# Matmul operands moved from bf16 to float32r: weight tiles, a new VectorE widening copy of transposed x, and resized pools

A Trainium2 kernel in Tile, reviewed for correctness before it was run.

## The reference

~~~python
import numpy as np
def setup_inputs():
    batch, m, k, n = 16, 512, 1024, 768
    return {
        "x": np.random.randn(batch, m, k).astype(np.float32),
        "w1": np.random.randn(k, n).astype(np.float32),
        "w2": np.random.randn(k, n).astype(np.float32),
    }
def reference(x: np.ndarray, w1: np.ndarray, w2: np.ndarray) -> np.ndarray:
    y1 = np.matmul(x, w1)
    y2 = np.matmul(x, w2)
    return (np.tanh(y1) * y2).astype(np.float32)
import numpy as _np_drawn
_drawn = setup_inputs
def setup_inputs():
    _np_drawn.random.seed(238801550)
    return _drawn()
~~~

## The kernel before

This version passed the check below.

~~~python
from contextlib import ExitStack
import concourse.bass as bass
import concourse.tile as tile
from concourse import mybir
from concourse._compat import with_exitstack
ACT = mybir.ActivationFunctionType
ALU = mybir.AluOpType
@with_exitstack
def kernel_body(
    ctx: ExitStack,
    tc: tile.TileContext,
    x: bass.AP,
    w1: bass.AP,
    w2: bass.AP,
    out: bass.AP,
):
    nc = tc.nc
    P = 128
    B, M, K = x.shape
    _, N = w1.shape
    BM = B * M
    KO = K // P
    MT = BM // P
    HALF = 256
    NC = N // HALF
    HEAD = 4
    AHEAD = 6
    bf16 = mybir.dt.bfloat16
    f32 = mybir.dt.float32
    xf = x.flatten_outer_dims().rearrange("(mt p) k -> mt p k", p=P)
    of = out.flatten_outer_dims().rearrange("(mt p) n -> mt p n", p=P)
    w1r = w1.rearrange("(ko ki) n -> ki ko n", ki=P)
    w2r = w2.rearrange("(ko ki) n -> ki ko n", ki=P)
    wpool = ctx.enter_context(tc.tile_pool(name="wpool", bufs=1))
    xpool = ctx.enter_context(tc.tile_pool(name="xpool", bufs=AHEAD + 2))
    xtpool = ctx.enter_context(tc.tile_pool(name="xtpool", bufs=AHEAD + 2))
    pspool = ctx.enter_context(tc.tile_pool(name="ps", bufs=8, space=bass.MemoryType.PSUM))
    tpool = ctx.enter_context(tc.tile_pool(name="tpool", bufs=4))
    opool = ctx.enter_context(tc.tile_pool(name="opool", bufs=4))
    w_b = [wpool.tile([P, NC, 2, HALF], bf16, name=f"w_b{k}") for k in range(KO)]
    pin = tc.keep_in_program_order
    xts = {}
    def load_w(k, c0, c1):
        for h, src in ((0, w1r), (1, w2r)):
            pin(nc.gpsimd.dma_start(
                w_b[k][:, c0:c1, h, :],
                src[:, k, c0 * HALF:c1 * HALF].rearrange("p (c j) -> p c j", j=HALF)))
    def load_x(mt):
        x_b = xpool.tile([P, K], bf16, tag="x_b", name="x_b")
        pin(nc.gpsimd.dma_start(x_b, xf[mt]))
        xT = xtpool.tile([P, KO, P], bf16, tag="xT", name="xT")
        pin(nc.sync.dma_start_transpose(xT, x_b))
        xts[mt] = xT
    def finish(mt, c, ps, o):
        t1 = tpool.tile([P, HALF], f32, tag="t1", name="t1")
        pin(nc.scalar.activation(t1, ps[:, :HALF], ACT.Tanh))
        pin(nc.vector.tensor_tensor(o[:, c * HALF:(c + 1) * HALF], t1, ps[:, HALF:], ALU.mult))
    def new_o():
        return opool.tile([P, N], f32, tag="o", name="o")
    def store(mt, o):
        pin(nc.sync.dma_start(of[mt], o))
    def mm(ps, mt, k, c):
        pin(nc.tensor.matmul(ps, xts[mt][:, k, :], w_b[k][:, c, :, :].rearrange("p h j -> p (h j)"),
                             start=k == 0, stop=k == KO - 1))
    def bank():
        return pspool.tile([P, 2 * HALF], f32, tag="ps", name="ps")
    load_x(0)
    load_w(0, 0, 2)
    load_x(1)
    load_w(1, 0, 2)
    load_x(2)
    load_w(2, 0, 2)
    load_x(3)
    for k in range(3, KO):
        load_w(k, 0, 2)
    for k in range(KO):
        load_w(k, 2, NC)
    for mt in range(HEAD, HEAD + AHEAD):
        load_x(mt)
    head = {(mt, c): bank() for mt in range(HEAD) for c in range(2)}
    for k in range(KO):
        for mt in range(HEAD):
            for c in range(2):
                mm(head[mt, c], mt, k, c)
    outs = [new_o() for _ in range(HEAD)]
    for mt in range(HEAD):
        for c in range(2):
            finish(mt, c, head[mt, c], outs[mt])
    for mt in range(HEAD):
        ps = bank()
        for k in range(KO):
            mm(ps, mt, k, 2)
        finish(mt, 2, ps, outs[mt])
        store(mt, outs[mt])
    for mt in range(HEAD, MT):
        if mt + AHEAD < MT:
            load_x(mt + AHEAD)
        o = new_o()
        for c in range(NC):
            ps = bank()
            for k in range(KO):
                mm(ps, mt, k, c)
            finish(mt, c, ps, o)
        store(mt, o)
_INS = ['x', 'w1', 'w2']
_OUTS = [((16, 512, 768), 'float32')]
def kernel(**inputs):
    import numpy as _np
    import concourse.bacc as _bacc
    import concourse.tile as _tile
    from concourse import mybir as _mybir
    from concourse.bass_utils import run_bass_kernel_spmd as _run
    nc = _bacc.Bacc("TRN2", target_bir_lowering=False, num_devices=1)
    arrays, args = {}, []
    for name in _INS:
        a = _np.ascontiguousarray(inputs[name])
        if a.dtype.kind in "iu":
            a = a.astype(_np.int64)
        arrays[f"in_{name}_dram"] = a
        args.append(nc.dram_tensor(f"in_{name}_dram", a.shape, _mybir.dt.from_np(a.dtype), kind="ExternalInput").ap())
    for i, (shape, dtype) in enumerate(_OUTS):
        dt = _mybir.dt.from_np(_np.dtype(dtype))
        args.append(nc.dram_tensor(f"out_{i}_dram", shape, dt, kind="ExternalOutput").ap())
    with _tile.TileContext(nc) as tc:
        kernel_body(tc, *args)
    r = _run(nc, [arrays], core_ids=[0])
    got = tuple(r.results[0][f"out_{i}_dram"] for i in range(len(_OUTS)))
    return got[0]
~~~

## The change

The kernel computes tanh(x·w1)·(x·w2) with the weights resident in SBUF and x streamed in 128-row tiles. The change keeps the weights in float32r instead of bf16, so that they lose less precision on loading. x is still loaded as bf16 and transposed by DMA, because the crossbar transpose takes 2-byte data, and VectorE then widens each transposed tile into a float32r tile for TensorE. The x pools are resized to AHEAD + 1 slots, the number of x tiles live in the steady loop, and tpool drops from four slots to three.

~~~diff
--- before.py
+++ after.py
@@ -25,20 +25,22 @@
     NC = N // HALF
     HEAD = 4
     AHEAD = 6
     bf16 = mybir.dt.bfloat16
+    f32r = mybir.dt.float32r
     f32 = mybir.dt.float32
     xf = x.flatten_outer_dims().rearrange("(mt p) k -> mt p k", p=P)
     of = out.flatten_outer_dims().rearrange("(mt p) n -> mt p n", p=P)
     w1r = w1.rearrange("(ko ki) n -> ki ko n", ki=P)
     w2r = w2.rearrange("(ko ki) n -> ki ko n", ki=P)
     wpool = ctx.enter_context(tc.tile_pool(name="wpool", bufs=1))
-    xpool = ctx.enter_context(tc.tile_pool(name="xpool", bufs=AHEAD + 2))
-    xtpool = ctx.enter_context(tc.tile_pool(name="xtpool", bufs=AHEAD + 2))
+    xpool = ctx.enter_context(tc.tile_pool(name="xpool", bufs=AHEAD + 1))
+    xtpool = ctx.enter_context(tc.tile_pool(name="xtpool", bufs=AHEAD + 1))
+    xrpool = ctx.enter_context(tc.tile_pool(name="xrpool", bufs=AHEAD + 1))
     pspool = ctx.enter_context(tc.tile_pool(name="ps", bufs=8, space=bass.MemoryType.PSUM))
-    tpool = ctx.enter_context(tc.tile_pool(name="tpool", bufs=4))
+    tpool = ctx.enter_context(tc.tile_pool(name="tpool", bufs=3))
     opool = ctx.enter_context(tc.tile_pool(name="opool", bufs=4))
-    w_b = [wpool.tile([P, NC, 2, HALF], bf16, name=f"w_b{k}") for k in range(KO)]
+    w_b = [wpool.tile([P, NC, 2, HALF], f32r, name=f"w_b{k}") for k in range(KO)]
     pin = tc.keep_in_program_order
     xts = {}
     def load_w(k, c0, c1):
         for h, src in ((0, w1r), (1, w2r)):
@@ -49,9 +51,11 @@
         x_b = xpool.tile([P, K], bf16, tag="x_b", name="x_b")
         pin(nc.gpsimd.dma_start(x_b, xf[mt]))
         xT = xtpool.tile([P, KO, P], bf16, tag="xT", name="xT")
         pin(nc.sync.dma_start_transpose(xT, x_b))
-        xts[mt] = xT
+        xR = xrpool.tile([P, KO, P], f32r, tag="xR", name="xR")
+        pin(nc.vector.tensor_copy(xR, xT))
+        xts[mt] = xR
     def finish(mt, c, ps, o):
         t1 = tpool.tile([P, HALF], f32, tag="t1", name="t1")
         pin(nc.scalar.activation(t1, ps[:, :HALF], ACT.Tanh))
         pin(nc.vector.tensor_tensor(o[:, c * HALF:(c + 1) * HALF], t1, ps[:, HALF:], ALU.mult))
~~~

## The check

The check is the build for the chip, then a run in the instruction-level simulator with its race detector on. The run must end, and the outputs must be finite and agree with the reference within bounds. The ways it can end:

A. it passes
B. a data race: two accesses to the same memory (SBUF, PSUM or DRAM) that nothing orders, a PSUM bank conflict among them
C. a semaphore race: a wait that different increments can meet, or an increment or clear that is not ordered with a wait and can change what the wait sees
D. deadlock or hang: instructions wait on each other for ever, whether the build finds the cycle, the simulator stops, or the run times out
E. NaN or inf turns up in an output or on the way
F. wrong values: finite, but they differ from the reference by more than the check allows
G. a read of memory that was never written or still holds another tile's data, or an access out of bounds
H. the build refuses the kernel: no space, an operand or instruction that the hardware rules do not allow, or a check of the builder such as low-precision accumulation
I. the chip stops the program with an error

## The review, before the run

**Space.** Bytes per partition:
- Weights: 8 × 6144 = 49152.
- x_b: 7 × 2048 = 14336, and xT the same.
- xR: 7 × 4096 = 28672.
- t1: 3 × 1024 = 3072.
- o: 4 × 3072 = 12288.

The total is about 119 KiB, which fits. PSUM is eight tiles of 2 KiB, so all eight banks are used.

**Dtypes.** The weight DMA from f32 to float32r counts as a cast. It is issued from `nc.gpsimd`, the queue on which the Trainium skill ("DMA: Bandwidth & Descriptors") allows casts. The transpose still moves bf16 from the sync queue. Both matmul operands are float32r, and the output is 512 fp32 columns, one bank. The copy has equal shapes `[P, KO, P]` on both sides. No refusal is visible.

**Numerics and initialisation.** x is rounded to bf16 as before and the weights are more precise, so the error should not grow. Each weight slice is loaded before its use, with chunks 0–1 first and chunk 2 next. Each group opens with `start=k == 0` in its own bank.

**Races.** Tile tracks every access to these tiles. x_b is released after its transpose, and xT now after the copy. All transposes share one queue.

**Steady loop.** At trip mt, `load_x(mt + AHEAD)` needs the xR slot of tile mt−1. That tile's matmuls precede its last `finish`, which precedes this copy on VectorE. Seven slots are enough here.

**Prologue, the place that deserves the least trust.** `load_x` runs for tiles 0–3 and then for `range(HEAD, HEAD + AHEAD)`, tiles 4–9. That makes ten calls before the first `finish`. Each one now issues `pin(nc.vector.tensor_copy(xR, xT))`. The multiply in `finish` is also pinned on VectorE. VectorE's pinned order is therefore copy 0 to copy 9, then the multiply of (0,0).

xR has seven slots, so copies 0–6 fill them. Copy 7 needs the slot of xR 0, and the chain runs as follows:
1. xR 0 is read by the head matmuls for c = 0 and 1, and again by `mm(ps, mt, k, 2)` in the later loop. It is free only after the c = 2 group of mt 0.
2. That group writes a ninth PSUM tile. The head dictionary `for mt in range(HEAD) for c in range(2)` already holds 4 × 2 = 8 banks of `bufs=8`.
3. The first bank is free only after both readers in `finish(0, 0)`: the tanh on ScalarE and `nc.vector.tensor_tensor(...)` on VectorE.
4. That multiply is pinned behind copies 7, 8 and 9.

Copy 7 thus waits for the matmul, the matmul for the bank, the bank for the multiply, and the multiply for copy 7. The cycle is closed and does not depend on timing. Returning to eight slots would only move it to copy 8; this order needs ten.

The old kernel also made ten loads with eight slots, but the instruction that waited was the DMA transpose on sync. Nothing on sync helps to free a PSUM bank: the pinned stores come later, and the four outs have four slots. TensorE, ScalarE and VectorE could proceed and free xT 0. The new copy moves the wait for the matmul operand's slot onto VectorE, which is itself the consumer of PSUM.

The one escape would be a loose meaning of `pin`. If it let a ready multiply overtake a blocked copy, the kernel would run. It cannot mean one order across all engines, because the old version would then have stalled on transpose 8. Order per engine fits both the name and the old pass. Slot allocation is resolved during the build, so the cycle should appear there.

Chances: A 8%, B 1%, C 1%, D 84%, E 0.5%, F 1%, G 0.5%, H 3.5%, I 0.5%.

Forecast: D.

## The result

The version deadlocked.

~~~text
DeadlockException: Deadlock detected!
Tile ps_276 (needed by I-277, InstMatmult from kernel.py::67) is waiting for a slot of tag 'ps' (without tag= or offset=, a tile's tag is its name) of pool 'ps' (bufs=8); all of that tag's slots are held by ps_176, ps_177, ps_178, ps_179, ps_180, ps_181, ps_182, ps_183.
Tile t1_261 (needed by I-262, InstActivation from kernel.py::60) is waiting for a slot of tag 't1' (without tag= or offset=, a tile's tag is its name) of pool 'tpool' (bufs=3); all of that tag's slots are held by t1_252, t1_255, t1_258.
Tile xR_162 (needed by I-163, InstTensorCopy from kernel.py::56) is waiting for a slot of tag 'xR' (without tag= or offset=, a tile's tag is its name) of pool 'xrpool' (bufs=7); all of that tag's slots are held by xR_104, xR_112, xR_144, xR_150, xR_156, xR_88, xR_96.
Tile x_b_636 (needed by I-637, InstDMACopy from kernel.py::52) is waiting for a slot of tag 'x_b' (without tag= or offset=, a tile's tag is its name) of pool 'xpool' (bufs=7); all of that tag's slots are held by x_b_328, x_b_372, x_b_416, x_b_460, x_b_504, x_b_548, x_b_592.
If the tiles on a line above must be live at the same time, raise bufs= for their tag or give some of them another tag.
  line 128, in kernel: with _tile.TileContext(nc) as tc:
~~~

## The repair

A later version passed the same check. Against the failing version:

~~~diff
--- before.py
+++ after.py
@@ -24,7 +24,7 @@
     HALF = 256
     NC = N // HALF
     HEAD = 4
-    AHEAD = 6
+    AHEAD = 3
     bf16 = mybir.dt.bfloat16
     f32r = mybir.dt.float32r
     f32 = mybir.dt.float32
@@ -33,9 +33,9 @@
     w1r = w1.rearrange("(ko ki) n -> ki ko n", ki=P)
     w2r = w2.rearrange("(ko ki) n -> ki ko n", ki=P)
     wpool = ctx.enter_context(tc.tile_pool(name="wpool", bufs=1))
-    xpool = ctx.enter_context(tc.tile_pool(name="xpool", bufs=AHEAD + 1))
-    xtpool = ctx.enter_context(tc.tile_pool(name="xtpool", bufs=AHEAD + 1))
-    xrpool = ctx.enter_context(tc.tile_pool(name="xrpool", bufs=AHEAD + 1))
+    xpool = ctx.enter_context(tc.tile_pool(name="xpool", bufs=HEAD + AHEAD))
+    xtpool = ctx.enter_context(tc.tile_pool(name="xtpool", bufs=HEAD + AHEAD))
+    xrpool = ctx.enter_context(tc.tile_pool(name="xrpool", bufs=HEAD + AHEAD))
     pspool = ctx.enter_context(tc.tile_pool(name="ps", bufs=8, space=bass.MemoryType.PSUM))
     tpool = ctx.enter_context(tc.tile_pool(name="tpool", bufs=3))
     opool = ctx.enter_context(tc.tile_pool(name="opool", bufs=4))
~~~

## Which parts matter

Each of these was run through the same check:

- only the part of the repair at lines 27 to 27 (from `AHEAD = 6`) of the failing version: deadlocked, as before
- only the part of the repair at lines 36 to 38 (from `xpool = ctx.enter_context(tc.tile_pool(name="xpool", bufs=AHEAD + 1))`) of the failing version: passed the check

## Why

**The fault.** Three code facts combine.

- The xR pool has too few slots for the prologue: `xrpool = ctx.enter_context(tc.tile_pool(name="xrpool", bufs=AHEAD + 1))` gives seven. The prologue calls `load_x` for tiles 0–3 and then `for mt in range(HEAD, HEAD + AHEAD)` for tiles 4–9, ten in all.
- The change adds `pin(nc.vector.tensor_copy(xR, xT))` to each call, on VectorE. The multiply in `finish` is pinned on the same engine.
- The head takes 4 × 2 = 8 banks, which is all of `bufs=8`.

**Code order.** First come the ten copies, then the eight head banks and their matmuls, then eight `finish` calls, then the c = 2 groups. The tile numbers agree. Each `load_x` uses six numbers, and the six loads of tiles 4–9 sit just before ps_176, so xR_162 belongs to tile 7. The head banks are ps_176 to ps_183. After 64 matmuls and four `o` tiles, t1_252 belongs to `finish` (0,0). Eight `finish` calls of three numbers each lead to ps_276, the c = 2 bank of mt 0.

**The cycle.**
1. Copy 7 (I-163), early in the code, needs an xR slot. Tiles 0–3 are still to be read by `mm(ps, mt, k, 2)`, and tiles 4–6 by the steady loop. All those matmuls come at or after I-277.
2. I-277 needs a ninth bank. Each of the eight holders is freed only after its multiply.
3. Every multiply stands behind copy 7 in VectorE's pinned order.

The message prints the slot waits for xR and ps. It does not print the third link, which follows from `pin`.

**The other two lines are consequences.** Three tanh results hold t1_252, t1_255 and t1_258, because their multiplies cannot run, so t1_261, in the fourth `finish`, finds no slot. x_b_328 to x_b_592 step by 44, the numbers used by one steady trip. They are tiles 10–16, and x_b_636 is tile 17. Their transposes are pinned on sync behind the stores of the head, which wait for multiplies.

The old version also made ten loads into eight slots and passed. There the waiting instruction was a transpose on sync, and no sync instruction was needed to free a bank.

**The repair.** The part runs decide. `AHEAD = 3` alone leaves pools of four and seven prologue loads, so copy 4 now blocks in the same way; it deadlocked. The three pool lines alone, `bufs=HEAD + AHEAD` with AHEAD at 6, give ten slots for ten loads and passed.

This is a cure. No prologue copy has to wait for a reader placed after a multiply that the copy precedes. In the steady loop, tile mt + AHEAD reuses the slot of tile mt − HEAD, whose matmuls and multiplies all come earlier in the code. `AHEAD = 3` is not needed; in the full repair it keeps the pools at seven slots.

**Not settled.** The three pool lines were run only together. By the code, `xrpool` is the one that matters: transposes 7–9 get xT slots that copies 0–2 free. `xrpool` alone is not run. The float32r weights and `tpool` at `bufs=3` are in the passing versions too, so neither has to be undone. That `pin` orders per engine is inferred from the code and the runs, since no text shown defines it.

## On a chip

The build stops, so no program reaches a chip. If this order were issued with the same waits, VectorE would hang at the eighth copy: the Trainium skill's "PSUM — Partial Sum Buffer" says VectorE's queue is strict FIFO, so the later multiply could not overtake. This rests on that page and the code; no chip run is shown.

## The review in hindsight

The review was right. The deciding step was "VectorE's pinned order is therefore copy 0 to copy 9, then the multiply of (0,0)", set against seven slots and eight full banks. It named xR tile 7 and the ninth bank, which are xR_162 and ps_276 in the message. Its "this order needs ten" agrees with the run of the pool lines alone. Its remark that eight slots would only move the wait to copy 8 is not run.

One step was thinner than it should be. "Copy 7 needs the slot of xR 0" follows one slot only. To close the cycle, all seven holders must be blocked. They are: tiles 1–3 also wait for a c = 2 group, and tiles 4–6 for the steady loop.

The review did not trace the t1 and x_b waits, which are consequences and do not affect the forecast.

## What to carry to other kernels

When a new copy with its own slot pool is put on an engine held to program order, count how many copies stand before that engine's first instruction that frees a PSUM bank. The pool must hold that many unless all the readers of some earlier tile can finish, and so free its slot, without waiting for a bank that this engine has yet to free. Size it from the prologue as well as the steady loop: here AHEAD + 1 slots met HEAD + AHEAD loads. Reducing the prefetch depth did not help here, where the pool size shrank with it, as the run with `AHEAD = 3` alone showed.
